# A change to a kernel

A Trainium2 kernel in Tile. Each change is traced through the code before it is run; then its result is given, and at the end why.

## The inputs

From the reference program:

~~~python
D_MODEL = 1024
BATCH = 1
SEQ = 128
DEPTH = 2
DEC_BATCH = 1
DEC_SEQ = 256
PAST_LEN = 128
GRID_W = 64
MIX_WIDTH = D_MODEL
A_WIDTH = MIX_WIDTH // 2
A_HEADS = 4
A_V_DIM = A_WIDTH // A_HEADS
A_QK_DIM = A_V_DIM // 2
B_WIDTH = MIX_WIDTH // 4
C_WIDTH = MIX_WIDTH - A_WIDTH - B_WIDTH
C_GROUPS = 4
C_GROUP_DIM = C_WIDTH // C_GROUPS
CHUNK = 128
CONV_W = 3
D_FF = 4 * D_MODEL
Q_BLOCK = 128
ROPE_BASE = 10000.0
ROPE_AXIS_DIM = A_QK_DIM // 2
IN_WIDTH = 3 * A_WIDTH + 3 * B_WIDTH + 2 * C_WIDTH
EPS = 1e-6
kernel_name = 'hybrid_diffattn_conv_chunkmlp_prefix_dit'
_drawn_inputs = setup_inputs
def setup_inputs(seed: int = 0) -> dict:
    key = jax.random.key(seed)
    ks = jax.random.split(key, 24)
    n = lambda k, s, sc: jax.random.normal(k, s, jnp.float32) * sc
    return {
        'x_prompt': n(ks[0], (BATCH, SEQ, D_MODEL), 1.0),
        'x_sample': n(ks[1], (DEC_BATCH, DEC_SEQ, D_MODEL), 1.0),
        'cache_k': n(ks[2], (DEC_BATCH, DEPTH, PAST_LEN, A_HEADS, 2 * A_QK_DIM), 1.0),
        'cache_v': n(ks[3], (DEC_BATCH, DEPTH, PAST_LEN, A_HEADS, A_V_DIM), 1.0),
        'c': n(ks[4], (DEC_BATCH, D_MODEL), 1.0),
        'c_ctx': n(ks[5], (D_MODEL,), 1.0),
        'w_mod': n(ks[6], (DEPTH, D_MODEL, 6 * D_MODEL), 0.5 * D_MODEL ** -0.5),
        'b_mod': n(ks[7], (DEPTH, 6 * D_MODEL), 0.02),
        'norm_mix': 1.0 + n(ks[8], (DEPTH, D_MODEL), 0.02),
        'norm_mlp': 1.0 + n(ks[9], (DEPTH, D_MODEL), 0.02),
        'w_in': n(ks[10], (DEPTH, D_MODEL, IN_WIDTH), D_MODEL ** -0.5),
        'lam_q1': n(ks[11], (DEPTH, A_QK_DIM), 0.1),
        'lam_k1': n(ks[12], (DEPTH, A_QK_DIM), 0.1),
        'lam_q2': n(ks[13], (DEPTH, A_QK_DIM), 0.1),
        'lam_k2': n(ks[14], (DEPTH, A_QK_DIM), 0.1),
        'subln': 1.0 + n(ks[15], (DEPTH, A_V_DIM), 0.02),
        'conv_w': n(ks[16], (DEPTH, CONV_W, B_WIDTH), CONV_W ** -0.5),
        'conv_b': n(ks[17], (DEPTH, B_WIDTH), 0.02),
        'w_s': n(ks[18], (DEPTH, C_GROUPS, CHUNK, CHUNK), CHUNK ** -0.5),
        'b_s': 1.0 + n(ks[19], (DEPTH, C_GROUPS, CHUNK), 0.02),
        'w_out': n(ks[20], (DEPTH, MIX_WIDTH, D_MODEL), MIX_WIDTH ** -0.5),
        'w_up': n(ks[21], (DEPTH, D_MODEL, D_FF), D_MODEL ** -0.5),
        'w_down': n(ks[22], (DEPTH, D_FF, D_MODEL), D_FF ** -0.5),
        'norm_final': 1.0 + n(ks[23], (D_MODEL,), 0.02),
    }
def setup_inputs(seed=0):
    import zlib
    import numpy as np
    out = dict(_drawn_inputs(seed))
    spreads = {}
    factors = {'norm_mix': 2.843,
     'norm_mlp': 4.576,
     'lam_q1': 6.32,
     'lam_k1': 6.1,
     'lam_q2': 7.442,
     'lam_k2': 8.0,
     'subln': 64.0,
     'conv_b': 24.869,
     'b_s': 25.344,
     'norm_final': 8.447,
     'cache_k': 8.0,
     'cache_v': 8.0}
    for name, (base, spread) in spreads.items():
        noise = np.random.default_rng([zlib.crc32(name.encode()), seed]).standard_normal(out[name].shape)
        drawn = base * np.exp(spread * noise) if base else spread * noise
        out[name] = __import__('jax').numpy.asarray(drawn.astype(out[name].dtype))
    for name, factor in factors.items():
        out[name] = (out[name] * factor).astype(out[name].dtype)
    return out
~~~

## The kernel

This version passes the check below. Parts that the changes do not touch are left out, as marked.

~~~python
import heapq
import math
from contextlib import ExitStack
import concourse.bass as bass
import concourse.tile as tile
from concourse import mybir
from concourse._compat import with_exitstack
F32 = mybir.dt.float32
F32R = mybir.dt.float32r
AF = mybir.ActivationFunctionType
ALU = mybir.AluOpType
AX = mybir.AxisListType
P = 128
DM = 1024
KT = DM // P
DEPTH = 2
TP = 128
TS = 256
T = TP + TS
NH = 4
GRID_W = 64
EPS = 1e-6
# ... lines 23 to 32 stand in the diff
    "later2": (4, 6),
    "spread": (2, 0),
    "final": (4, 3, 3, 3),
    "rstd": (3, 9),
# ... lines 37 to 48 left out
    "at12": (1, 1),
    "k0": (1, 1),
    "k1": (5, 5),
    "k2": (1, 3),
# ... lines 53 to 59 stand in the diff
    "cv0": (1, 3),
    "cv1": (2, 2),
# ... lines 62 to 77 stand in the diff
GROUPS = ((0, 0, TP), (1, TP, T))
S_BMOD, S_NMIX, S_NMLP, S_SUBLN, S_CW, S_CB = 0, 48, 56, 64, 65, 71
S_LAYER = 73
S_FINAL = DEPTH * S_LAYER
S_ALL = S_FINAL + KT
# ... lines 83 to 89 stand in the diff
    work = ctx.enter_context(tc.tile_pool(name="work", bufs=2))
    ps = ctx.enter_context(tc.tile_pool(name="ps", bufs=1, space=bass.MemoryType.PSUM))
# ... lines 92 to 101 stand in the diff
    bs = const.tile([P, DEPTH, 2, P], F32, name="bs")
    rp = const.tile([P, 2, TS], F32, name="rp")
    ones_d = const.tile([P, P], F32, name="ones_d")
    nc.vector.memset(ones_d, 1.0 / DM)
    sel = const.tile([P, 2], F32, name="sel")
    sh = const.tile([P, KT, 32], F32, name="sh")
# ... lines 108 to 112 left out
    nc.scalar.activation(se, c_sb, AF.Exp, scale=-1.0)
# ... lines 114 to 118 left out
    def start(gen, delay=0):
        clock[1] += 1
        heapq.heappush(queue, (clock[0] + delay, clock[1], gen))
    def step():
        _, _, gen = heapq.heappop(queue)
        wait = next(gen, None)
        if wait is not None:
            start(gen, wait)
    def go(gen):
        wait = next(gen, None)
        if wait is not None:
            start(gen, wait)
    def tick(n=1):
        for _ in range(n):
            clock[0] += 1
            while queue and queue[0][0] <= clock[0]:
                step()
# ... lines 136 to 139 left out
    def once(f, *args):
        f(*args)
        yield from ()
    def steps(gen, n, every):
        for i in range(n):
            next(gen, None)
            if i < n - 1:
                yield every
    ready = []
    state = {"chunk": 0}
    def raw_chunk(src):
        r = wpool.tile([P, 1024], F32, tag="raw", name="raw", bufs=6)
        nc.sync.dma_start(r, src)
        return r
    def refill(r=None):
        i = state["chunk"]
        if i == wall.shape[0]:
            return
        state["chunk"] = i + 1
        if r is None:
            r = raw_chunk(wall[i])
        hi = wpool.tile([P, 1024], F32R, tag="whi", name="whi", bufs=4)
        lo = wpool.tile([P, 1024], F32R, tag="wlo", name="wlo", bufs=4)
        ready.append((hi, lo))
        nc.scalar.copy(hi, r)
        yield 2
        nc.vector.tensor_sub(lo, r, hi.bitcast(F32))
    def chunk():
        return ready.pop(0)
    def acc_tile(name="acc"):
# ... lines 170 to 177 stand in the diff
        mm(out, wh[wsl], al[asl], start=False, stop=False)
        mm(out, wl[wsl], ah[asl], start=False, stop=last)
    modv = [const.tile([P, 6, KT, 2], F32, name=f"modv{d}") for d in range(DEPTH)]
    amix = [const.tile([P, KT, 2], F32, name=f"amix{d}") for d in range(DEPTH)]
    amlp = [const.tile([P, KT, 2], F32, name=f"amlp{d}") for d in range(DEPTH)]
    def mod_done(d, v, base, dts=slice(0, KT)):
# ... lines 184 to 187 left out
        if v in (1, 4):
            nc.vector.scalar_tensor_tensor(
# ... lines 190 to 193 left out
                ALU.add,
                ALU.mult,
            )
    def mod_products():
# ... lines 198 to 209 stand in the diff
                            mm(
                                pm[32 * j : 32 * j + 32, own],
                                sct[:, kt, :],
                                w[:, (4 * k + j) * width : (4 * k + j + 1) * width],
# ... lines 214 to 221 stand in the diff
    hh = const.tile([P, KT, TE], F32R, name="hh")
    hl = const.tile([P, KT, TE], F32R, name="hl")
    cb = const.tile([P, 2, DM], F32, name="cb")
    rows = const.tile([P, 256], F32R, name="rows")
    pick = const.tile([P, 4, 2], F32R, name="pick")
    def spread_silu():
        part = work.tile([P, 2, KT, 32], F32, name="part", tag="e")
# ... lines 229 to 239 left out
        for g in range(2):
            out = cb[:, g].rearrange("p (k j c) -> p j k c", k=KT, j=4)
            for j in (0, 2):
                pb = misc_tile("pb")
# ... lines 244 to 260 left out
    products = mod_products()
    sums = mod_sums()
    stat = {}
    def stat_tile(dt, eng=nc.gpsimd):
        sq = temp("sq")
        nc.scalar.activation(sq, x[:, dt, :], AF.Square)
        if dt == 0:
            stat["sq0"] = sq
        elif dt == 1:
            stat["acc"] = work.tile([P, T], F32, name="sacc", bufs=1)
            nc.vector.scalar_tensor_tensor(stat["acc"], stat["sq0"], 8.0 * EPS, sq, ALU.add, ALU.add)
        else:
            eng.tensor_add(stat["acc"], stat["acc"], sq)
    def rsqrt_refined(y, a, ms):
        nc.vector.tensor_mul(a, y, y)
        nc.vector.scalar_tensor_tensor(a, a, -0.5, ms, ALU.mult, ALU.mult)
        nc.vector.scalar_tensor_tensor(y, a, 1.5, y, ALU.add, ALU.mult)
# ... lines 278 to 284 stand in the diff
        yield 2
        a = work.tile([P, T], F32, name="rtmp", tag="rtmp", bufs=1)
        rsqrt_refined(y, a, pm[:, 0:T])
# ... lines 288 to 308 stand in the diff
    def scaled_high(dt, scale):
        for g, a, b in GROUPS:
            nc.scalar.activation(hh[:, dt, a:b], x[:, dt, a:b], AF.Identity, scale=scale[:, dt, g : g + 1])
    def scaled_low(dt, scale):
        for g, a, b in GROUPS:
            nc.vector.scalar_tensor_tensor(
                hl[:, dt, a:b], x[:, dt, a:b], scale[:, dt, g : g + 1], hh[:, dt, a:b].bitcast(F32),
                ALU.mult, ALU.subtract,
            )
    def shift_columns(shift):
        nc.scalar.copy(hh[:, :, T:TE], shift)
        nc.vector.tensor_sub(hl[:, :, T:TE], shift, hh[:, :, T:TE].bitcast(F32))
    def residual(dt, pacc, gate):
        for g, a, b in GROUPS:
            nc.vector.scalar_tensor_tensor(
                x[:, dt, a:b], pacc[:, a:b], gate[:, dt, g : g + 1], x[:, dt, a:b], ALU.mult, ALU.add
            )
# ... lines 326 to 333 stand in the diff
            yield 1
            scaled_low(dt, scale)
            stat_tile(dt)
        elif last:
            yield 1
            stat_tile(dt)
            final_scale(dt)
    def proj_tiles(a, n=1, cols=T, name="acc", order=tuple(range(KT)), later=0, make=acc_tile):
        w = [chunk() for _ in range(n)]
        pt = [make(name) for _ in range(n)]
        for i0, kt in enumerate(order):
            for i in range(n):
                mm3(pt[i][:, 0:cols], w[i], a, (slice(None), slice(kt * P, kt * P + P)),
                    (slice(None), kt, slice(0, cols)), i0 == 0, i0 == KT - 1)
                tick()
        for _ in range(n):
            start(refill(), later) if later else go(refill())
        return pt if n > 1 else pt[0]
    def proj_tokens(a, width):
# ... lines 353 to 355 left out
        per = 1024 // width
        for c in range(KT // per):
            wh, wl = chunk()
            for i in range(per):
                kt = c * per + i
                cols = slice(i * width, i * width + width)
                for tt in range(T // P):
# ... lines 363 to 365 left out
                    mm(o, ah, wh[:, cols], start=(kt == 0 and tt % n == 0), stop=False)
                    mm(o, ah, wl[:, cols], start=False, stop=False)
                    mm(o, al, wh[:, cols], start=False, stop=(kt == KT - 1 and (tt % n == n - 1 or tt == 2)))
                    if width == 512 or tt < 2:
# ... lines 370 to 396 stand in the diff
        li = 0.8 - 0.6 * math.exp(-0.3 * d)
        lv = work.tile([P, 4, 64], F32, name="lv", tag="e")
        nc.sync.dma_start(lv, lam[d])
        yield 2
# ... lines 401 to 410 left out
    for d in range(DEPTH):
        lay = d * S_LAYER
        wt = {name: waits[d] for name, waits in WAIT.items() if len(waits) == DEPTH}
        a = (hh, hl)
        bias = work.tile([P, 2 * NPRE[d], 2], F32, name=f"bias{d}", bufs=1)
        def evict(i):
            h = i // 2
            if i % 2 == 0:
                for g, s0, s1, off in KSEG:
                    nc.vector.tensor_mul(k_t[:, h, off : off + s1 - s0], pre[i][:, s0:s1], stat["rstd"][:, s0:s1])
            else:
                nc.vector.scalar_tensor_tensor(
                    q_t[:, h], pre[i][:, 0:T], 0.125, stat["rstd"], ALU.mult, ALU.mult
                )
        def mixer_tiles():
            mix = wpool.tile([P, HALF * T], F32, tag="hidL", name="mix")
            return (
                mix[:, 0:1152].rearrange("p (h t) -> p h t", h=3),
                mix[:, 1152:2688].rearrange("p (h t) -> p h t", h=3),
                mix[:, 2688:4224].rearrange("p (n c) -> p n c", n=3),
                mix[:, 4224:4736],
# ... lines 432 to 529 stand in the diff
            nc.vector.tensor_sub(y[:, 1, i], yf, y[:, 0, i].bitcast(F32))
        LO, HI = slice(0, 64), slice(64, 128)
        parts = {}
        def rope_apply(t):
            rt = work.tile([P, 2, TS], F32, name="rt", tag="rope", bufs=1)
            s, t1 = rt[:, 0], rt[:, 1]
# ... lines 536 to 539 left out
        def keys(h):
            k = k_t[:, h % 3]
            nc.sync.dma_start(k[:, TP : 2 * TP], ck[d, h])
            nc.sync.dma_start(kT_out[d, h], k[:, 0:TP])
            yield wt["k0"]
# ... lines 545 to 558 stand in the diff
            rope_apply(q[:, TP:T])
            yield wt["q1"]
            qs = work.tile([P, 2, TS], F32R, name="qs")
            parts[h].append(qs)
            for c, own in enumerate((LO, HI)):
                nc.scalar.copy(qs[own, c], q[own, TP:T])
# ... lines 565 to 590 stand in the diff
                for g, s0, s1, off in KSEG:
# ... lines 592 to 598 stand in the diff
            nk = TP if u == 0 else T
# ... lines 600 to 612 stand in the diff
                nc.vector.tensor_reduce(nm[:, c : c + 1], sc[c][:, 0:nk], AX.X, ALU.max, negate=True)
            yield wt["at1"]
            e = work.tile([P, 2, T], F32, name="e", tag="e")
            s = work.tile([P, 2], F32, name="s")
# ... lines 617 to 627 left out
            pt = misc_tile("pt")
# ... lines 629 to 631 left out
            if u == 0:
                at_tiles[h] = (
                    work.tile([P, P], F32, name="atp"),
                    work.tile([P, 3, TS], F32, name="ats"),
# ... lines 636 to 644 left out
            cols = slice(h * P, h * P + P)
            po = acc_tile("po")
# ... lines 647 to 670 left out
            pt = acc_tile("pot")
# ... lines 672 to 680 left out
        def conv_input(ct, gc, px, cz):
            for s0, s1, off in ZSEG:
                nc.vector.tensor_mul(z[:, s0 + off : s1 + off], px[:, s0:s1], gc[:, s0:s1])
            yield wt["cv0"]
            w = lambda i: sm[:, lay + S_CW + 2 * i + ct : lay + S_CW + 2 * i + ct + 1]
            b = sm[:, lay + S_CB + ct : lay + S_CB + ct + 1]
            nc.scalar.activation(cz, z[:, 0 : T + 1], AF.Identity, bias=b, scale=w(0))
            yield wt["cv1"]
            for i in (1, 2):
                nc.vector.scalar_tensor_tensor(cz, z[:, i : T + 1 + i], w(i), cz, ALU.mult, ALU.add)
        def conv_output(ct, pb, cz):
            yf = temp("yf")
            for s0, s1, off in ZSEG:
# ... lines 694 to 708 stand in the diff
                g = 2 * ct + g2
                for i in range(3):
                    mm(pm[64 * g2 : 64 * g2 + 64, i * P : i * P + P], vsn[:, i, 64 * g : 64 * g + 64], wsT[:, g, :],
                       start=True, stop=True)
# ... lines 713 to 717 left out
        def chunk_mlp(ct):
# ... lines 719 to 721 left out
            yf = temp("yf")
            nc.vector.tensor_mul(yf, pu[:, 0:T], mx.rearrange("p a b -> p (a b)"))
            start(split_y(NH + 2 + ct, yf), 1)
        if d == 0:
# ... lines 726 to 750 stand in the diff
        for i, pt in enumerate(nat):
            nc.scalar.copy(vsn[:, i, :], pt)
        for ct in range(2):
            chunk_mlp(ct)
        shift_columns(modv[d][:, 3])
        ya = (y[:, 0], y[:, 1])
        for i0 in range(0, KT, 2):
            outs = proj_tiles(ya, 2, T, "po2", (4, 5, 6, 0, 1, 2, 7, 3))
            for i in range(2):
                go(finish_x(i0 + i, outs[i], modv[d][:, 2], amlp[d]))
        if d == 1:
# ... lines 762 to 780 stand in the diff
                nc.vector.tensor_sub(al[:, i], r, ah[:, i].bitcast(F32))
            if f == 0:
                pts = proj_tiles(a, 2, TE, "pup")
                go(rstd_of_x())
                for i, pt in enumerate(pts):
                    go(hidden(i, pt, 5 + 2 * i))
            for i in range(2 - 2 * f, HALF):
                go(hidden(i, proj_tiles(a, 1, TE, "pup")))
            last = f == 1 and d + 1 == DEPTH
# ... lines 790 to 796 stand in the diff
                    mm3(pt[:, cols], w, (ah, al), (slice(None), slice(k * P, k * P + P)),
                        (slice(None), kt, cols), kt == 0, kt == HALF - 1)
                    tick()
            for dt in range(KT - 1 if last else KT):
                pt = acc_tile("pdn")
# ... lines 802 to 810 stand in the diff
        cols = slice(a, b)
        nc.vector.scalar_tensor_tensor(
            x[:, dt, cols], pt[:, cols], gate[:, dt, g : g + 1], x[:, dt, cols], ALU.mult, ALU.add
# ... lines 814 to 827 left out
        for k in range(0, KT, 2):
            eng = nc.gpsimd if k == 4 else nc.vector
# ... lines 830 to 835 left out
    for group in reversed(GROUPS):
        pt = acc_tile("pdn")
# ... lines 838 to 847 left out
def _pack(inp):
    import numpy as np
    A = {k: np.asarray(v) for k, v in inp.items()}
    xt = np.concatenate([A["x_prompt"][0], A["x_sample"][0]], 0).T
    out = {"xT": xt.reshape(KT, P, T).transpose(1, 0, 2)}
    out["cT"] = np.stack([A["c_ctx"], A["c"][0]], 1).reshape(KT, P, 2).transpose(1, 0, 2)
# ... lines 854 to 873 stand in the diff
            chunks.append(_tiles(w, U0 + ct * P))
        for i in range(KT):
            chunks.append(_tiles(A["w_out"][d], i * P))
# ... lines 877 to 887 left out
    small = np.zeros((P, S_ALL), np.float32)
    lam = np.stack([A[n] for n in ("lam_q1", "lam_k1", "lam_q2", "lam_k2")], 1)
# ... lines 890 to 909 left out
    out["rope"] = np.stack([np.tile(cs, (2, 1)), np.tile(sn, (2, 1))], 1).astype(np.float32)
    out["ident"] = np.eye(P, dtype=np.float32)
    return {k: np.ascontiguousarray(v) for k, v in out.items()}
def kernel(**inputs):
# ... lines 914 to 919 left out
    for name, a in packed.items():
        arrays[f"in_{name}_dram"] = a
        args.append(nc.dram_tensor(f"in_{name}_dram", a.shape, mybir.dt.from_np(a.dtype), kind="ExternalInput").ap())
    for i, (shape, dtype) in enumerate(_OUTS):
        args.append(nc.dram_tensor(f"out_{i}_dram", shape, mybir.dt.from_np(np.dtype(dtype)), kind="ExternalOutput").ap())
# ... lines 925 to 933 left out
~~~

## The check

Each version is built for the chip and then run in the instruction-level simulator with its race detector on. The run must end, and the outputs must be finite and agree with the reference within bounds. A version can fail by a data race, a semaphore race, a deadlock, NaN or inf, wrong values, a read of memory that it has not written, or a refusal by the build. The simulator fills memory that was never written with NaN and refuses most reads of bytes that still belong to an earlier tile. Tile gives a tile its slot at its first write; tiles of one tag take their slots in the order in which the code first writes them, while other ready work may be reordered; a deadlock over slots is found when the kernel is built. The race detector takes semaphore waits and drains, with what follows from them, as order. Queue order serves between TensorE's matmuls and transposes, except in the row-tile case below; on another engine it does not order a compute instruction's write after an earlier compute instruction's read, whatever the distance. It also counts as data races, when nothing orders them, two engines on one PSUM bank and 32-partition quadrant, reads included; two matmuls from different row tiles of one tiling mode into one bank and quadrant; and two Pool instructions in which different Q7 cores both read or both write the same 16 partitions, the cores being counted from each operand's start partition. A wait on an engine's compute instruction covers its earlier compute instructions. Most reads of SBUF or PSUM bytes last written under another tensor's name are refused, padding included.

## Change 1, to the kernel above

~~~diff
--- before.py
+++ after.py
@@ -23,10 +23,10 @@
 FT = 4 * DM // P
 HALF = FT // 2
 NPRE = (3, 3)
-PARTS = 4
+PARTS = (1, 1, 2, 4)
 WAIT = {
-    "sums_up": (8, 7),
-    "sums_down": (5, 0),
+    "sums_up": (6, 7),
+    "sums_down": (4, 0),
     "hid0": (1, 1),
     "hid1": (3, 3),
     "later": (4, 4),
@@ -53,7 +53,7 @@
     "q0": (1, 1),
     "q1": (5, 6),
     "q2": (1, 2),
-    "fh0": (14, 16),
+    "fh0": (16, 32),
     "fh1": (2, 5),
     "fh2": (2, 2),
     "fh3": (5, 5),
@@ -62,16 +62,16 @@
     "cv2": (2, 3),
     "cm0": (1, 1),
     "sy": (2, 2),
-    "normed": (3, 3),
-    "wait_normed": (1, 28),
+    "normed": (3, 2),
+    "wait_normed": (18, 50),
     "mix": (4, 4),
-    "heads": (4, 1),
-    "mods": (5, 0),
-    "mods0": (2, 0),
-    "sums": (7, 0),
-    "sums0": (58, 0),
-    "unit0": (24, 17),
-    "head": (24, 24),
+    "heads": (1, 4),
+    "mods": (8, 0),
+    "mods0": (14, 0),
+    "sums": (12, 0),
+    "sums0": (150, 0),
+    "unit0": (24, 24),
+    "head": (24, 23),
     "late": (0, 0),
     "unit": (8, 8),
 }
@@ -83,7 +83,7 @@
 Q0, K0, V0, GB0, GC0, XI0, U0, VS0 = 0, 512, 1024, 1536, 1792, 2048, 2304, 2560
 TE = T + 2
 @with_exitstack
-def dit_kernel(ctx, tc, xT, cT, wmod, wmodT, wall, ck, cv, ws, lam, bs_in, small, rope, ident_in, yT, kT_out, v_out):
+def dit_kernel(ctx, tc, xT, cT, wmod, wmodT, wall, wfirst, ck, cv, ws, lam, bs_in, small, rope, ident_in, yT, kT_out, v_out):
     nc = tc.nc
     const = ctx.enter_context(tc.tile_pool(name="const", bufs=1))
     wpool = ctx.enter_context(tc.tile_pool(name="wpool", bufs=1))
@@ -92,10 +92,10 @@
     ET = mybir.EngineType
     ctx.enter_context(tc.manual_schedule(engines={ET.PE, ET.Activation, ET.DVE, ET.Pool}))
     mm = nc.tensor.matmul
+    c_sb = const.tile([P, KT, 2], F32, name="c_sb")
+    nc.sync.dma_start(c_sb, cT)
     ahead = wpool.tile([P, 1024], F32, tag="raw", name="raw", bufs=6)
     nc.sync.dma_start(ahead, wmod[0, 0])
-    c_sb = const.tile([P, KT, 2], F32, name="c_sb")
-    nc.sync.dma_start(c_sb, cT)
     ident = const.tile([P, P], F32, name="ident")
     x = const.tile([P, KT, T], F32, name="x")
     sm = const.tile([P, S_ALL], F32, name="sm")
@@ -170,8 +170,8 @@
         return ps.tile([P, 512], F32, tag="acc", name=name, bufs=4)
     def misc_tile(name="misc"):
         return ps.tile([P, 512], F32, tag="misc", name=name, bufs=3)
-    def temp(name):
-        return work.tile([P, T], F32, name=name, tag="tA", bufs=4)
+    def temp(name, cols=T):
+        return work.tile([P, TE], F32, name=name, tag="tA", bufs=4)[:, 0:cols]
     def mm3(out, w, a, wsl, asl, first, last):
         (wh, wl), (ah, al) = w, a
         mm(out, wh[wsl], ah[asl], start=first, stop=False)
@@ -198,12 +198,13 @@
         for i, (d, v) in enumerate(MOD_PE):
             pm = ps.tile([P, 256], F32, tag="mod", name="pm", bufs=1)
             tr = work.tile([P, KT, 32], F32, name="tr", tag="rtmp", bufs=1)
-            n = per = PARTS if i == 0 else 1
-            width = 256 // n
-            for f in range(n):
-                own = slice(f * width, f * width + width)
-                for q in range(KT // per):
-                    w = ahead if (i, f, q) == (0, 0, 0) else raw_chunk(wmod[i, f * KT // per + q])
+            pieces = tuple((sum(PARTS[:f]), m) for f, m in enumerate(PARTS)) if i == 0 else ((0, KT),)
+            for t0, m in pieces:
+                own = slice(32 * t0, 32 * (t0 + m))
+                width = 32 * m
+                per = KT // m
+                for q in range(m):
+                    w = ahead if (i, t0, q) == (0, 0, 0) else raw_chunk(wmod[i, t0 + q])
                     for k in range(per):
                         kt = q * per + k
                         for j in range(4):
@@ -214,8 +215,11 @@
                                 start=(kt == 0),
                                 stop=(kt == KT - 1),
                             )
+                    if i > 0 and q % 2 == 1:
+                        yield
+                if i == 0:
                     yield
-                dts = slice(f * KT // n, (f + 1) * KT // n)
+                dts = slice(t0, t0 + m)
                 nc.vector.transpose(tr[:, dts].rearrange("p a b -> p (a b)"), pm[:, own])
                 mod_done(d, v, tr[:, :, 0:2], dts)
                 yield
@@ -278,7 +282,9 @@
     def rstd_of_x():
         pm = misc_tile("pstat")
         mm(pm[:, 0:T], ones_d, stat["acc"], start=True, stop=True)
-        y = stat["rstd"] = work.tile([P, T], F32, name="rstd", bufs=1)
+        stat["rstd1"] = work.tile([P, TE], F32, name="rstd", bufs=1)
+        nc.gpsimd.memset(stat["rstd1"][:, T:TE], 1.0)
+        y = stat["rstd"] = stat["rstd1"][:, 0:T]
         yield 2
         nc.scalar.activation(y, pm[:, 0:T], AF.Ln)
         nc.scalar.activation(y, y, AF.Exp, scale=-0.5)
@@ -288,21 +294,17 @@
     def normed(scale, shift, every):
         def times(dt):
             t = temp("t")
-            for g, a, b in GROUPS:
-                nc.vector.scalar_tensor_tensor(
-                    t[:, a:b], x[:, dt, a:b], scale[:, dt, g : g + 1], stat["rstd"][:, a:b], ALU.mult, ALU.mult
-                )
+            nc.vector.tensor_mul(t, x[:, dt], stat["rstd"])
             return t
         t = times(0)
         for dt in range(KT):
             for g, a, b in GROUPS:
-                nc.scalar.activation(hh[:, dt, a:b], t[:, a:b], AF.Identity, bias=shift[:, dt, g : g + 1])
+                nc.scalar.activation(
+                    t[:, a:b], t[:, a:b], AF.Identity, bias=shift[:, dt, g : g + 1], scale=scale[:, dt, g : g + 1]
+                )
+            nc.scalar.copy(hh[:, dt, 0:T], t)
             ahead = times(dt + 1) if dt + 1 < KT else None
-            for g, a, b in GROUPS:
-                nc.vector.scalar_tensor_tensor(
-                    hl[:, dt, a:b], t[:, a:b], shift[:, dt, g : g + 1], hh[:, dt, a:b].bitcast(F32),
-                    ALU.add, ALU.subtract,
-                )
+            nc.vector.tensor_sub(hl[:, dt, 0:T], t, hh[:, dt, 0:T].bitcast(F32))
             t = ahead
             if dt + 1 < KT:
                 yield every
@@ -326,8 +328,15 @@
     def final_scale(dt, cols=slice(0, T)):
         xs = x[:, dt, cols]
         nc.scalar.activation(xs, xs, AF.Identity, scale=sm[:, S_FINAL + dt : S_FINAL + dt + 1])
-    def finish_x(dt, pacc, gate, scale, last=False):
-        residual(dt, pacc, gate)
+    def finish_x(dt, pacc, gate, scale, last=False, gated=False):
+        if gated:
+            u = temp("u")
+            for g, a, b in GROUPS:
+                nc.scalar.activation(u[:, a:b], pacc[:, a:b], AF.Identity, scale=gate[:, dt, g : g + 1])
+            yield 1
+            nc.vector.tensor_add(x[:, dt], x[:, dt], u)
+        else:
+            residual(dt, pacc, gate)
         if scale is not None:
             yield 1
             scaled_high(dt, scale)
@@ -370,27 +379,35 @@
                         tick(1 if tt < 2 else 2)
             go(refill())
         return out
-    def shift_products(raws, bias, t0, t1):
-        n = t1 - t0
-        pb = misc_tile("psh")
-        for r in range(2):
-            for j in range(4):
-                kt = 4 * r + j
-                mm(pb[32 * j : 32 * j + 32, 0 : n * P], sh[:, kt, :], raws[:, t0:t1, kt * P : kt * P + P],
-                   start=(r == 0), stop=(r == 1))
+    def shift_products(raws, bias, ranges):
+        pbs = []
+        for t0, t1 in ranges:
+            pb = misc_tile("psh")
+            pbs.append(pb)
+            for r in range(2):
+                for j in range(4):
+                    kt = 4 * r + j
+                    mm(pb[32 * j : 32 * j + 32, 0 : (t1 - t0) * P], sh[:, kt, :], raws[:, kt, t0 * P : t1 * P],
+                       start=(r == 0), stop=(r == 1))
         yield 2
-        sb = work.tile([P, 512], F32, name="shb", tag="e")
-        nc.scalar.copy(sb[:, 0 : n * P], pb[:, 0 : n * P])
-        yield 2
+        sb = work.tile([P, 6 * P], F32, name="shb", tag="e")
+        for (t0, t1), pb in zip(ranges, pbs):
+            nc.scalar.copy(sb[:, t0 * P : t1 * P], pb[:, 0 : (t1 - t0) * P])
+        yield 3
         po = misc_tile("psb")
+        n = ranges[-1][1]
         for i in range(n):
             mm(po[:, 2 * i : 2 * i + 2], sb[:, i * P : i * P + P], sel, start=True, stop=True)
         yield 2
-        nc.vector.tensor_copy(bias[:, t0:t1], po[:, 0 : 2 * n].rearrange("p (i g) -> p i g", g=2))
+        nc.vector.tensor_copy(bias, po[:, 0 : 2 * n].rearrange("p (i g) -> p i g", g=2))
     z = const.tile([P, T + 3], F32, name="z")
     nc.gpsimd.memset(z, 0.0)
     ZSEG = ((0, TP, 1), (TP, T, 2))
     KSEG = ((0, 0, TP, 0), (1, TP, T, 2 * TP))
+    kl_t = [const.tile([P, 2, T], F32R, name=f"kl{i}") for i in range(2)]
+    qp_t = [const.tile([P, 2, TP], F32, name=f"qp{i}") for i in range(3)]
+    for t in (*kl_t, *qp_t):
+        nc.gpsimd.memset(t.bitcast(F32), 0.0)
     neg_lam = const.tile([P, DEPTH], F32, name="neg_lam")
     subg = const.tile([P, DEPTH], F32, name="subg")
     def lambdas(d):
@@ -432,98 +449,6 @@
                 mix[:, 4736:5248].rearrange("p (g t) -> p g t", g=NH),
                 mix[:, 5248:6016].rearrange("p (n c) -> p n c", n=3),
             )
-        if d == 0:
-            raws = wpool.tile([P, 2 * NPRE[d], 1024], F32, tag="hidH", name="raws")
-            w2 = [refill(raws[:, i]) for i in range(2 * NPRE[d])]
-            spread = spread_silu()
-            def load_raw(i):
-                nc.sync.dma_start(raws[:, i], wall[i])
-            def split(i):
-                next(w2[i])
-                next(w2[i], None)
-            def scaled(dt):
-                scaled_high(dt, amix[d])
-                scaled_low(dt, amix[d])
-            def load_x(dt):
-                nc.sync.dma_start(x[:, dt], xT[:, dt])
-            next(products)
-            nc.sync.dma_start(sm, small)
-            next(products)
-            load_raw(0)
-            load_x(0)
-            load_x(1)
-            for i in range(1, 4):
-                load_raw(i)
-            nc.sync.dma_start(ident, ident_in)
-            next(w2[0])
-            next(products)
-            next(w2[0], None)
-            for dt in range(2):
-                scaled(dt)
-            for i in range(1, 4):
-                split(i)
-            pre = [acc_tile("pkq") for _ in range(4)]
-            w4 = [chunk() for _ in range(4)]
-            def pre_step(j, kt):
-                mm3(pre[j][:, 0:T], w4[j], a, (slice(None), slice(kt * P, kt * P + P)),
-                    (slice(None), kt, slice(0, T)), kt == 0, kt == KT - 1)
-                tick()
-            for f in range(PARTS - 1):
-                for s in range(8):
-                    pre_step(s // 2, 2 * f + s % 2)
-                    if s in ((5, 6), (0, 2), (0, 1))[f]:
-                        next(products)
-                for dt in (2 * f + 2, 2 * f + 3):
-                    load_x(dt)
-                if f == PARTS - 2:
-                    for i in (4, 5):
-                        load_raw(i)
-                next(products)
-                for dt in (2 * f + 2, 2 * f + 3):
-                    scaled(dt)
-                for dt in (2 * f, 2 * f + 1):
-                    stat_tile(dt, eng=nc.vector)
-                if f == 0:
-                    next(spread)
-            for dt in (KT - 2, KT - 1):
-                stat_tile(dt, eng=nc.vector)
-            def shifted():
-                yield from steps(products, KT + 1, 2)
-                nc.vector.tensor_copy(sh[:, :, 0:2], modv[0][:, 0])
-                yield wt["wait_normed"]
-                yield from normed(amix[d], modv[d][:, 0], wt["normed"])
-            start(shifted(), 1)
-            start(steps(spread, 4, 3), wt["spread"])
-            start(rstd_of_x(), wt["rstd"])
-            q_t, k_t, v_t, cv_t, wsT, vsn = mixer_tiles()
-            for k in (4, 5):
-                start(w2[k], 4 * k - 14)
-            for i in range(4):
-                start(once(evict, i), 10 + i)
-            for j in range(4):
-                for kt in (KT - 2, KT - 1):
-                    pre_step(j, kt)
-            for _ in range(2):
-                start(refill(), wt["later2"])
-            for i in (4, 5):
-                pre.append(proj_tiles(a, 1, T, "pkq", later=wt["later"], make=misc_tile if i == 4 else acc_tile))
-                evict(i)
-        else:
-            q_t, k_t, v_t, cv_t, wsT, vsn = mixer_tiles()
-            start(rstd_of_x(), wt["rstd"])
-            pre = proj_tiles(a, 2, TE, "pkq")
-            def evict_all(i):
-                nc.vector.tensor_copy(bias[:, i], pre[i][:, T:TE])
-                evict(i)
-            for i in range(2):
-                start(once(evict_all, i), 1 + i)
-            def norm_part():
-                yield wt["wait_normed"]
-                yield from normed(amix[d], modv[d][:, 0], wt["normed"])
-            start(norm_part())
-            for i in range(2, 2 * NPRE[d]):
-                pre.append(proj_tiles(a, 1, TE, "pkq", later=wt["later"]))
-                evict_all(i)
         def split_y(i, yf):
             nc.scalar.copy(y[:, 0, i], yf)
             yield wt["sy"]
@@ -545,14 +470,14 @@
             rope_apply(k[:, 2 * TP :])
             yield wt["k1"]
             kh = work.tile([P, 2, T], F32R, name="kh")
-            kl = work.tile([P, T], F32R, name="kl")
+            kl = kl_t[h % 2]
             parts[h] = [kh, kl]
             for c, own in enumerate((LO, HI)):
                 nc.scalar.copy(kh[own, c], k[own, TP:])
             yield wt["k2"]
             for c, (own, other) in enumerate(((LO, HI), (HI, LO))):
                 nc.scalar.copy(kh[other, c], k[own, TP:])
-                nc.vector.tensor_sub(kl[own], k[own, TP:], kh[own, c].bitcast(F32))
+                nc.vector.tensor_sub(kl[own, c], k[own, TP:], kh[own, c].bitcast(F32))
         def queries(h):
             q = q_t[:, h % 3]
             yield wt["q0"]
@@ -565,26 +490,121 @@
             yield wt["q2"]
             for c, (own, other) in enumerate(((LO, HI), (HI, LO))):
                 nc.vector.tensor_sub(qs[other, c], q[own, TP:T], qs[own, c].bitcast(F32))
+        def first_head(h):
+            for g, s0, s1, off in KSEG:
+                kk = k_t[:, h, off : off + s1 - s0]
+                nc.scalar.activation(kk, kk, AF.Identity, bias=bias[:, 2 * h, g : g + 1])
+            go(keys(h))
+            yield wt["fh1"]
+            qb = bias[:, 2 * h + 1]
+            for c, own in enumerate((LO, HI)):
+                nc.scalar.activation(qp_t[h % 3][own, c], q_t[own, h, 0:TP], AF.Identity, bias=qb[own, 0:1])
+            nc.scalar.activation(q_t[:, h, TP:T], q_t[:, h, TP:T], AF.Identity, bias=qb[:, 1:2])
+            yield wt["fh2"]
+            go(queries(h))
+            yield wt["fh3"]
         def first_heads():
-            for h in range(NPRE[d]):
-                if h != 1:
-                    if d == 0:
-                        yield from shift_products(raws, bias, 2 * h, 2 * h + 4 - h)
-                    qb = bias[:, 2 * h + 1 : 2 * h + 4 - h : 2]
-                    nc.vector.tensor_scalar_mul(qb, qb, 0.125)
-                if h == 2:
-                    yield wt["fh0"]
-                for g, s0, s1, off in KSEG:
-                    kk = k_t[:, h, off : off + s1 - s0]
-                    nc.scalar.activation(kk, kk, AF.Identity, bias=bias[:, 2 * h, g : g + 1])
-                go(keys(h))
-                yield wt["fh1"]
-                for g, s0, s1, off in KSEG:
-                    qq = q_t[:, h, s0:s1]
-                    nc.scalar.activation(qq, qq, AF.Identity, bias=bias[:, 2 * h + 1, g : g + 1])
-                yield wt["fh2"]
-                go(queries(h))
-                yield wt["fh3"]
+            yield from shift_products(raws, bias, ((0, 4), (4, 6)))
+            qb = bias[:, 1::2]
+            nc.vector.tensor_scalar_mul(qb, qb, 0.125)
+            yield from first_head(0)
+            yield from first_head(1)
+            yield wt["fh0"]
+            yield from first_head(2)
+        if d == 0:
+            n = 2 * NPRE[d]
+            raws = wpool.tile([P, KT, n * P], F32, tag="hidH", name="raws")
+            pre = [(acc_tile if i < 4 else misc_tile)("pkq") for i in range(n)]
+            spread = spread_silu()
+            def load_x(dt):
+                nc.sync.dma_start(x[:, dt], xT[:, dt])
+            def split(kt):
+                nc.sync.dma_start(raws[:, kt], wfirst[kt])
+                hi = wpool.tile([P, 1024], F32R, tag="whi", name="whi", bufs=4)
+                lo = wpool.tile([P, 1024], F32R, tag="wlo", name="wlo", bufs=4)
+                pieces = (0, 3, 6) if kt == 0 else (0, 6)
+                for p0, p1 in zip(pieces, pieces[1:]):
+                    cols = slice(p0 * P, p1 * P)
+                    nc.scalar.copy(hi[:, cols], raws[:, kt, cols])
+                    nc.vector.tensor_sub(lo[:, cols], raws[:, kt, cols], hi[:, cols].bitcast(F32))
+                return hi, lo
+            def pre_step(i, kt, w):
+                mm3(pre[i][:, 0:T], w, a, (slice(None), slice(i * P, i * P + P)),
+                    (slice(None), kt, slice(0, T)), kt == 0, kt == KT - 1)
+                tick()
+            def warm(n):
+                for _ in range(n):
+                    mm(pre[0][:, 0:P], ones_d, ones_d, start=True, stop=True)
+            q_t, k_t, v_t, cv_t, wsT, vsn = mixer_tiles()
+            warm(8)
+            next(products)
+            nc.sync.dma_start(sm, small)
+            load_x(0)
+            warm(5)
+            next(products)
+            scaled_high(0, amix[d])
+            scaled_low(0, amix[d])
+            w = split(0)
+            for kt in range(KT):
+                ahead_w = None
+                for i in range(n):
+                    pre_step(i, kt, w)
+                    if kt == KT - 1:
+                        start(once(evict, i), 1)
+                    elif i == 0:
+                        if kt < 2:
+                            load_x(kt + 1)
+                        if kt in (0, 1, 3):
+                            next(products)
+                        ahead_w = split(kt + 1)
+                        if 0 < kt < KT - 2:
+                            load_x(kt + 2)
+                    elif i == 1:
+                        if kt in (0, 1, 3):
+                            next(products)
+                        scaled_high(kt + 1, amix[d])
+                        scaled_low(kt + 1, amix[d])
+                    elif i == 3:
+                        for dt in ((0,), (1, 2))[kt] if kt < 2 else (kt + 1,):
+                            stat_tile(dt, eng=nc.vector)
+                    if (kt, i) in ((5, 4), (6, 2), (6, 5), (7, 2)):
+                        next(products)
+                    if (kt, i) == (6, 4):
+                        start(rstd_of_x(), 1)
+                    if (kt, i) == (7, 2):
+                        for j in range(4):
+                            start(refill(), 1 + 3 * j)
+                    if (kt, i) == (7, 4):
+                        next(products)
+                        nc.vector.tensor_copy(sh[:, :, 0:2], modv[0][:, 0])
+                        shift_columns(modv[0][:, 0])
+                        start(first_heads(), wt["heads"])
+                w = ahead_w
+            nc.sync.dma_start(ident, ident_in)
+            start(steps(spread, 5, 3), wt["spread"])
+            start(normed(amix[d], modv[d][:, 0], wt["normed"]), wt["wait_normed"])
+        else:
+            q_t, k_t, v_t, cv_t, wsT, vsn = mixer_tiles()
+            start(rstd_of_x(), wt["rstd"])
+            pre = proj_tiles(a, 2, TE, "pkq")
+            def evict_all(i):
+                nc.vector.tensor_copy(bias[:, i], pre[i][:, T:TE])
+                if i % 2 == 1:
+                    nc.vector.tensor_scalar_mul(bias[:, i], bias[:, i], 0.125)
+                evict(i)
+            for i in range(2):
+                start(once(evict_all, i), 1 + i)
+            start(first_head(0), wt["heads"])
+            def norm_part():
+                yield wt["wait_normed"]
+                yield from normed(amix[d], modv[d][:, 0], wt["normed"])
+            start(norm_part())
+            for i in range(2, 2 * NPRE[d]):
+                pre.append(proj_tiles(a, 1, TE, "pkq", later=wt["later"]))
+                evict_all(i)
+                if i == 3:
+                    start(first_head(1), 1)
+            start(first_head(2), wt["fh0"])
         def later_heads():
             for h in range(NPRE[d], NH):
                 pk = proj_tiles(a, name="pk")
@@ -592,7 +612,9 @@
                     nc.scalar.copy(k_t[:, h % 3, off : off + s1 - s0], pk[:, s0:s1])
                 go(keys(h))
                 pq = proj_tiles(a, name="pq")
-                nc.scalar.mul(q_t[:, h % 3], pq[:, 0:T], 0.125)
+                for c, own in enumerate((LO, HI)):
+                    nc.scalar.mul(qp_t[h % 3][own, c], pq[own, 0:TP], 0.125)
+                nc.scalar.mul(q_t[:, h % 3, TP:T], pq[:, TP:T], 0.125)
                 go(queries(h))
         at_tiles = {}
         def attention(h, u):
@@ -600,13 +622,12 @@
             kh, kl, qs = parts[h]
             sc = [misc_tile("sc") for c in range(2)]
             for c in range(2):
-                r = slice(64 * c, 64 * c + 64)
                 if u == 0:
-                    mm(sc[c][:, 0:TP], q_t[r, h % 3, 0:TP], k_t[r, h % 3, 0:TP], start=True, stop=True)
+                    mm(sc[c][:, 0:TP], qp_t[h % 3][:, c], k_t[:, h % 3, 0:TP], start=True, stop=True)
                 else:
                     cols = slice((u - 1) * P, u * P)
                     mm(sc[c][:, 0:T], qs[:, c, cols], kh[:, c], start=True, stop=False)
-                    mm(sc[c][:, 0:T], qs[r, c, cols], kl[r], start=False, stop=True)
+                    mm(sc[c][:, 0:T], qs[:, c, cols], kl[:, c], start=False, stop=True)
             yield wt["at0"]
             nm = work.tile([P, 2], F32, name="nm")
             for c in range(2):
@@ -694,15 +715,37 @@
                 nc.vector.tensor_mul(yf[:, s0:s1], pb[:, s0:s1], cz[:, s0 + off - 1 : s1 + off - 1])
             yield wt["cv2"]
             yield from split_y(NH + ct, yf)
-        def conv(ct):
-            pg = proj_tiles(a, name="pgc")
-            gc = work.tile([P, T], F32, name="gc", tag="tB", bufs=2)
-            nc.scalar.copy(gc, pg[:, 0:T])
-            px = proj_tiles(a, name="pxi")
-            cz = work.tile([P, T + 1], F32, name="cz", tag="tB", bufs=2)
-            go(conv_input(ct, gc, px, cz))
-            pb = proj_tiles(a, name="pgb")
-            go(conv_output(ct, pb, cz))
+        def with_norm(t, pt):
+            nc.vector.tensor_mul(t, pt[:, 0:TE], stat["rstd1"])
+            for g, s0, s1 in GROUPS:
+                nc.scalar.activation(t[:, s0:s1], t[:, s0:s1], AF.Identity, bias=t[:, T + g : T + g + 1])
+        def after(gen, t, pt):
+            with_norm(t, pt)
+            yield 1
+            yield from gen
+        def conv(ct, pre=False):
+            cols = TE if pre else T
+            pg = proj_tiles(a, 1, cols, "pgc")
+            gc = work.tile([P, TE], F32, name="gc", tag="tB", bufs=2)
+            if pre:
+                with_norm(gc, pg)
+            else:
+                nc.scalar.copy(gc[:, 0:T], pg[:, 0:T])
+            px = proj_tiles(a, 1, cols, "pxi")
+            cz = work.tile([P, TE], F32, name="cz", tag="tB", bufs=2)[:, 0 : T + 1]
+            if pre:
+                xi = temp("xi", TE)
+                go(after(conv_input(ct, gc, xi, cz), xi, px))
+            else:
+                go(conv_input(ct, gc, px, cz))
+            pb = proj_tiles(a, 1, cols, "pgb")
+            if pre:
+                nonlocal y
+                y = wpool.tile([P, 2, KT, T], F32R, tag="hidH", name="y")
+                bf = temp("gb", TE)
+                go(after(conv_output(ct, bf, cz), bf, pb))
+            else:
+                go(conv_output(ct, pb, cz))
         def chunk_mix(ct, mx):
             pm = misc_tile("pmix")
             for g2 in range(2):
@@ -726,25 +769,24 @@
             nc.sync.dma_start(rp, rope)
         nc.sync.dma_start(cv_t, cv[d])
         nc.sync.dma_start(wsT, ws[d])
-        start(first_heads(), wt["heads"])
         if d == 0:
             nc.sync.dma_start(bs, bs_in)
             for i in range(DEPTH):
                 start(lambdas(i), 4 + 4 * i)
-            start(steps(products, 3 * KT + 3, wt["mods"]), wt["mods0"])
-            start(steps(sums, 2 * KT, wt["sums"]), wt["sums0"])
+            start(steps(products, 3 * (KT // 2 + 1), wt["mods"]), wt["mods0"])
+            start(steps(sums, 4, wt["sums"]), wt["sums0"])
         def units(h):
             for u in range(3):
                 go(attention(h, u))
                 yield wt["unit"]
         for h in range(NH):
             start(units(h), wt["unit0"] + wt["head"] * h + (wt["late"] if h > 1 else 0))
+        y = None
+        conv(0, True)
         nat = proj_tokens(a, 512)
         for i, pt in enumerate(nat):
             nc.scalar.copy(v_t[:, i, :], pt)
         nc.sync.dma_start(v_out[d], v_t[:, 0, :])
-        y = wpool.tile([P, 2, KT, T], F32R, tag="hidH", name="y")
-        conv(0)
         later_heads()
         conv(1)
         nat = proj_tokens(a, 256)
@@ -762,19 +804,18 @@
             start(steps(sums, 2 * KT, wt["sums_up"]), 2)
         for f in range(2):
             if d == 0:
-                start(steps(sums, 16, wt["sums_up"]), 2)
+                start(steps(sums, 20, wt["sums_up"]), 2)
             ah = wpool.tile([P, HALF, T], F32R, tag="hidH", name="ah")
             al = wpool.tile([P, HALF, T], F32R, tag="hidL", name="al")
             def hidden(i, pt, wait=0):
                 if wait:
                     yield wait
-                r = temp("relu")
-                ub = work.tile([P, 2], F32, name="ub")
-                nc.vector.tensor_copy(ub, pt[:, T:TE])
-                nc.vector.tensor_mul(r, pt[:, 0:T], stat["rstd"])
+                r = temp("relu", TE)
+                nc.vector.tensor_mul(r, pt[:, 0:TE], stat["rstd1"])
                 yield wt["hid0"]
                 for g, s0, s1 in GROUPS:
-                    nc.scalar.activation(r[:, s0:s1], r[:, s0:s1], AF.Relu, bias=ub[:, g : g + 1])
+                    nc.scalar.activation(r[:, s0:s1], r[:, s0:s1], AF.Relu, bias=r[:, T + g : T + g + 1])
+                r = r[:, 0:T]
                 nc.scalar.activation(r, r, AF.Square)
                 nc.scalar.copy(ah[:, i], r)
                 yield wt["hid1"]
@@ -790,7 +831,7 @@
             if f == 1 and not last:
                 shift_columns(modv[d + 1][:, 0])
             if d == 0:
-                start(steps(sums, 24, wt["sums_down"]), 2)
+                start(steps(sums, 30 - 8 * f, wt["sums_down"] + f), 2)
             def down(pt, w, c, cols):
                 for k in range(8):
                     kt = c * 8 + k
@@ -802,9 +843,9 @@
                 for c in range(2):
                     down(pt, chunk(), c, slice(0, T))
                     go(refill())
-                go(finish_x(dt, pt, modv[d][:, 5], amix[d + 1] if f == 1 and not last else None, last))
+                go(finish_x(dt, pt, modv[d][:, 5], amix[d + 1] if f == 1 and not last else None, last, True))
     gate = modv[DEPTH - 1][:, 5]
-    y = work.tile([P, T], F32, name="rstd", bufs=1)
+    y = work.tile([P, TE], F32, name="rstd", bufs=1)[:, 0:T]
     newton = work.tile([P, T], F32, name="rtmp", tag="rtmp", bufs=1)
     def finish_part(dt, group, pt):
         g, a, b = group
@@ -854,20 +895,29 @@
     wm = A["w_mod"].reshape(DEPTH, KT, P, 6, KT, 4, 32)
     mods = [wm[d, :, :, v].transpose(0, 1, 3, 2, 4).reshape(KT, P, 1024) for d, v in MOD_PE]
     d, v = MOD_PE[0]
-    first = wm[d, :, :, v].reshape(KT // PARTS, PARTS, P, PARTS, KT // PARTS, 4, 32).transpose(3, 0, 2, 1, 5, 4, 6)
-    mods[0] = first.reshape(KT, P, 1024)
+    first = []
+    for f, m in enumerate(PARTS):
+        t0 = sum(PARTS[:f])
+        part = wm[d, :, :, v, t0 : t0 + m].reshape(m, KT // m, P, m, 4, 32).transpose(0, 2, 1, 4, 3, 5)
+        first.append(part.reshape(m, P, 1024))
+    mods[0] = np.concatenate(first)
     out["wmod"] = np.stack(mods)
     wm = A["w_mod"].reshape(DEPTH, DM, 6, KT, P)
     out["wmodT"] = np.stack([wm[d, :, v].transpose(1, 2, 0) for d, v in MOD_DVE])
     chunks = []
+    out["wall"] = None
     for d in range(DEPTH):
         w = A["w_in"][d]
         kq = [_tiles(w, base + h * P) for h in range(NH) for base in (K0, Q0)]
         wv = w[:, V0 : V0 + 512].reshape(4, 2, P, 512).transpose(0, 2, 1, 3)
         convs = [[_tiles(w, base + ct * P) for base in (GC0, XI0, GB0)] for ct in range(2)]
         n = 2 * NPRE[d]
-        chunks += kq[:n] + list(wv.reshape(4, P, 1024))
-        chunks += convs[0] + kq[n:] + convs[1]
+        wv = list(wv.reshape(4, P, 1024))
+        if d == 0:
+            out["wfirst"] = np.stack(kq[:n]).reshape(n, P, KT, P).transpose(2, 1, 0, 3).reshape(KT, P, n * P)
+        else:
+            chunks += kq[:n]
+        chunks += convs[0] + wv + kq[n:] + convs[1]
         wv = w[:, VS0 : VS0 + 256].reshape(2, 4, P, 256).transpose(0, 2, 1, 3)
         chunks += list(wv.reshape(2, P, 1024))
         for ct in range(2):
~~~

### Trace

1. Hunks in order.
- `PARTS` = (1,1,2,4); new `WAIT` delays; argument `wfirst`; DMA order.
- `temp` (tag tA) widened to TE=386.
- `mod_products`: uneven pieces in `pm`, new yields.
- `rstd1` [P,386] with a Pool memset; `normed` works in place; gated `finish_x`.
- `shift_products`: two misc banks, `sb` 768 columns (tag e).
- Constant `kl_t`, `qp_t`; `first_head`.
- Layer-0 prologue: `raws` (hidH), `pre` on 4 acc and 2 misc banks.
- K=128 scores; `conv(0, True)` before V; `y` allocated there.
- `sums` counts; `hidden`; `_pack`.

2. Packing. `out["wall"] = None` puts `wall` before `wfirst`, as in the signature. Chunks run `convs[0]`, `wv`, `kq[n:]`, `convs[1]`, the order of consumption. `wfirst[kt]` is [128,768], the shape of `raws[:, kt]`.

3. `products`. Entry 0 has 8 steps: two before the loop, two each at kt=0, 1, 3, finishing dt 0; 1; 2-3; 4-7. Each precedes `scaled_high(kt + 1, ...)`. Entry 1 has 5 steps: (5,4), (6,2), (6,5), (7,2), (7,4), then `sh` and `shift_columns`. Let c be the clock at (6,4); the loop ends at c+7. The other 15 steps end at c+21+112=c+133; `shift_columns(modv[d][:, 3])` comes at c+7+128=c+135, taking 8 ticks per `chunk_mlp`. Each `start=(kt == 0)` follows a finished piece, so no open group loses its bits.

4. Loads. x tiles: 0; 1 (kt 0); 2, 3 (kt 1); 4 to 7 (kt 2 to 5). `stat_tile` covers 0, then 1-2, up to 7 at (6,3), ahead of `rstd_of_x` at c+1. Ln and Exp come at c+3, queued before `evict(0)`; refinement comes at c+5. So `evict(0)` and `evict(1)` read a written but unrefined rstd. The Trainium skill, "ScalarE: Activation LUTs", gives exp up to 165 ULP, about 2e-5 relative: small, not a gross error.

5. Slots. Misc holds `pre[4]`, `pre[5]`, `pstat`. At c+7 the two `psh` tiles take the slots of `pstat` (freed c+5) and `pre[4]` (`evict(4)` queued first at c+7). Refills fall at c+5, 8, 11, 14; the first `chunk()` finds one entry whose `lo` was written at c+7, the second finds three more. `raws` is last read at c+7, long before `y` is first written; both are 24576 B.

6. Does `normed` overwrite `hh` too early or too late? Layer 0: dt is written at c+25+3dt; `pgb` reads kt before tick c+24+kt; `proj_tokens` reads kt after c+31+4kt. For dt=0: 24<25≤31; dt=7: 31<46<59. Layer 1 (s = clock after the first pair): written at s+51+2dt, `pgb` at s+49+kt, tokens after s+56+4kt. Both windows hold. `with_norm` keeps columns T, T+1 as shift·W because `rstd1[:, T:TE]` is memset to 1.0.

7. `kl_t[h % 2]` has no slot guard. Layer 0: head 0 scores at c+31, 39, 47; head 2 writes at c+55; head 1 scores end at c+71, head 3 writes at c+78. Layer 1: head 0 scores at s+56, 64, 72; head 2 writes at s+64+1+5+3=s+73; head 1 ends s+95, head 3 writes s+105. The narrowest margin is one tick, on the right side. The off halves of `kl_t` and `qp_t` are zero from `memset(t.bitcast(F32), 0.0)` under their own names, so K=128 gives the old sums. `qp_t[0]` is rewritten at c+79 and s+104, after `attention(0, 0)`. Pool touches SBUF only, from partition 0. Whether an F32-view write may feed an F32R matmul, the Trainium skill does not say; this stays open.

8. `kh` (two slots) for layer-1 head 2 is first written on ScalarE at s+70, while head 0's `kh` is read at s+72. ScalarE stalls until those matmuls. A cycle needs a TensorE instruction up to s+72 to depend on later ScalarE work. `normed` ends at s+65, and weights refilled in the window are used later. The misc slots for `sc` depend on the attention delays, which are left out.

9. `v_t` is now written 56 ticks after the units are started instead of 32; head 0's last unit starts at 40. The lines and delays that place the `po` matmuls are left out. The heads' writes of `y` follow the assignment of `y`, since only the score stage runs at tick 24.

10. `sums`. Before: 16+2·(16+24)=96. Now: 4+20+30+20+22=96. Each run fits its phase: 186<192, 116, 118, 107<128. At the start of the f=1 down pass 74 steps are done against 72; at the first down pass 24 against 32. `MOD_DVE` is left out.

11. SBUF bytes per partition, padded to 32. wpool: 24576+16384+16384+24576+24576=106496. const: x 12288, hh+hl 24704, cb 8192, bs+rp 4096, kl_t 6144, qp_t 3072, z 1568, sh, sct, rows 3072, modv+amix+amlp 1024, ident+ones 1024, sm 640, small about 256: 66080. work: e 6144, kh 6144, ats 6144, tA 6272, qs 4096, tB 3136, rope 2048, rstd 1568, rtmp+sacc 3072, atp 1024, small 256: 39904. Total 212480. The Trainium skill, "SBUF — State Buffer", gives about 208 KiB, 212992 B. By that figure the printed tiles fit with a few hundred bytes spare, after a growth of about 6.2 KB; tiles in left-out lines cannot be added.

12. Remaining operands. `tensor_mul(t, pt[:, 0:TE], rstd1)` has one PSUM input. `qb[own, 0:1]` starts on the partition of its input; `tensor_sub(kl[own, c], ...)` has both inputs in one quadrant. `warm` writes `pre[0]` before its `start` at kt=0. tA at c+32 holds `gb`, `yf` and at most two `t`: four slots.

13. Weighing. No printed line gives a certain fault. Possible ones, in the order met: space refusal (step 11), slot deadlock (step 8), early read of `v_t` (step 9). The riskiest visible access is the unguarded `kl_t[0]` rewrite, closed by `start(first_head(2), wt["fh0"])` with 32, landing at s+73 after s+72. The forecast is a pass, at moderate confidence.

Verdict before the run: it passes the check (chance of passing: 60 in 100).

### Result

The version passed the check.

## Why change 1 passed

A near version read memory that it had not written, or went out of bounds:

~~~text
RuntimeError: Attempt to read data for sbuf tensor wlo_779 (id: 86) accessed memory that's potentially conflicting with
  - wlo_435 (line 521, id: 59)
~~~

From that version to this one (the hunks that bear on the fault; 5 others are left out):

~~~diff
--- before.py
+++ after.py
@@ -567,4 +572,7 @@
                     if (kt, i) == (6, 4):
                         start(rstd_of_x(), 1)
+                    if (kt, i) == (7, 2):
+                        for j in range(4):
+                            start(refill(), 1 + 3 * j)
                     if (kt, i) == (7, 4):
                         next(products)
@@ -573,7 +581,4 @@
                         start(first_heads(), wt["heads"])
                 w = ahead_w
-            go(refill())
-            for i in range(3):
-                start(refill(), 3 + 3 * i)
             nc.sync.dma_start(ident, ident_in)
             start(steps(spread, 5, 3), wt["spread"])
~~~

The easiest place to break is the hand-over from the new layer-0 prologue to `conv(0, True)`. `refill` publishes its pair before the pair is complete: `ready.append((hi, lo))`, the copy into `hi`, `yield 2`, and only then `nc.vector.tensor_sub(lo, r, ...)`. The rule comes from the code: `chunk()` may pop a pair only two ticks after its refill began, or `mm3` reads `wl` ahead of its first write.

The near version ran `go(refill())` after the kt loop, and no printed line ticks between there and the first `proj_tiles`. The `mm3` calls for kt=0 and kt=1 were therefore traced before the write of `lo`. The message fits: `wlo_779` was read while the bytes still belonged to `wlo_435`, likely a `lo` from `split`, which shares the four `wlo` slots.

This version has `start(refill(), 1 + 3 * j)` at `(kt, i) == (7, 2)`. With c the clock at (6,4), (7,2) is c+4, the first refill begins at c+5 and writes `lo` at c+7, inside the tick of the last `pre_step`, before the pop. No tick is spare: the same line at (7,3) would write `lo` at c+8, after the kt=0 read (not run). The pass is a simulator result and settles nothing about the chip.

The trace in hindsight. Step 5 decided it: the first popped `lo` is written at c+7. Step 13 ranked `kl_t[0]` riskiest and did not name this access, which has no spare tick and is where the near version failed. One count is false: step 5, "the second finds three more"; it finds four, since the first `proj_tiles` ends with `go(refill())` at c+15. Steps 8, 9 and 10 rested on left-out lines; step 11 guessed the small tiles. The result settles space, the slot deadlock and the `v_t` read, and for builder and simulator only the F32-view memset of step 7.

To carry over. When a change moves the first consumer of a prefetch list whose producer appends a tile before a `yield` and writes it after, count the ticks from the producer's start to the first pop and confirm that the last write is traced before the first read.
